# A change to a kernel

A Trainium2 kernel in raw Bass. Each change is traced through the code before it is run; then its result is given, and at the end why.

## The inputs

From the reference program:

~~~python
D_MODEL = 1024
BATCH = 1
SEQ = 512
DEPTH = 2
GRID_W = 64
Q_BLOCK = 128
ROPE_THETA = 10000.0
EPS = 1e-6
GQA_HEADS = 8
GQA_KV_HEADS = 2
GQA_GROUP = GQA_HEADS // GQA_KV_HEADS
GQA_HEAD_DIM = 64
GQA_WIDTH = GQA_HEADS * GQA_HEAD_DIM
GQA_KV_WIDTH = GQA_KV_HEADS * GQA_HEAD_DIM
MLA_HEADS = 8
MLA_Q_RANK = 256
MLA_KV_RANK = 128
MLA_NOPE_DIM = 64
MLA_ROPE_DIM = 32
MLA_V_DIM = 64
MLA_QK_DIM = MLA_NOPE_DIM + MLA_ROPE_DIM
MLA_WIDTH = MLA_HEADS * MLA_V_DIM
MIX_WIDTH = GQA_WIDTH + MLA_WIDTH
IN_SIZES = (GQA_WIDTH, GQA_KV_WIDTH, GQA_KV_WIDTH, MLA_Q_RANK, MLA_KV_RANK + MLA_ROPE_DIM)
IN_WIDTH = sum(IN_SIZES)
IN_OFFSETS = tuple(int(v) for v in np.cumsum(IN_SIZES)[:-1])
MEM_TOKENS = 256
MEM_HEADS = 4
MEM_HEAD_DIM = 128
MEM_WIDTH = MEM_HEADS * MEM_HEAD_DIM
N_EXPERTS = 16
EXPERT_FF = 512
EC_CAPACITY_FACTOR = 2
CHUNK = 64
D_MIX = D_MODEL
A_WIDTH = D_MIX // 4
A_HEADS = 4
A_HEAD_DIM = A_WIDTH // A_HEADS
A_BLOCK = 128
POOL_WINDOWS = (2, 4, 8, 16)
def setup_inputs(seed=0):
    out = dict(first_inputs(seed))
    for name, value in second_inputs(seed + 1).items():
        if name != "x":
            out[name + "_2"] = value
    return out
def setup_inputs(seed=0):
    import zlib
    import numpy as np
    out = dict(_drawn_inputs(seed))
    spreads = {}
    factors = {'ln_mem': 7.04, 'ln_mem_kv': 4.555, 'a_vnorm_g_2': 4.468, 'conv_b_2': 2.714}
    for name, (base, spread) in spreads.items():
        noise = np.random.default_rng([zlib.crc32(name.encode()), seed]).standard_normal(out[name].shape)
        drawn = base * np.exp(spread * noise) if base else spread * noise
        out[name] = __import__('jax').numpy.asarray(drawn.astype(out[name].dtype))
    for name, factor in factors.items():
        out[name] = (out[name] * factor).astype(out[name].dtype)
    return out
~~~

## The kernel

This version passes the check below. Parts that the changes do not touch are left out, as marked.

~~~python
from contextlib import ExitStack
import concourse.bass as bass
from concourse import mybir
F32 = mybir.dt.float32
F32R = mybir.dt.float32r
ALU = mybir.AluOpType
ACT = mybir.ActivationFunctionType
AX = mybir.AxisListType
EPS = 1e-6
KB = 1024
NT = 4
D = 1024
# ... lines 13 to 31 left out
    def mark(self, *keys):
        self.n += self.step
        for k in keys:
            self.val[k] = self.n
        return self.sem, self.step
    def point(self, *key):
        self.val[key] = self.n
    def at(self, *key):
        assert not self.strict or key in self.val, key
        return self.sem, self.val.get(key, 0)
    def free(self, b, n):
        return self.sem, self.val.get(("free", b, n), 0)
# ... lines 44 to 46 left out
    def wait_ge(self, sem, value):
        if self.seen.get(id(sem), 0) < value:
            self.eng.wait_ge(sem, value)
            self.seen[id(sem)] = value
# ... lines 51 to 56 left out
SEQ = dict(mix=(4, 0, 1, 2, 3, 5, 6, 7), mem=(0, 1, 2, 3))
POS = {kind: {p: i for i, p in enumerate(seq)} for kind, seq in SEQ.items()}
SQ_PAST = {0: 4, 5: 1, 6: 2, 7: 3}
class Order:
# ... lines 61 to 70 left out
    def do(self, *step):
        self.steps.append(step)
# ... lines 73 to 89 left out
    def load(self, after=None):
# ... lines 91 to 121 left out
    def fm(self, src, ns, N=512):
        i = self.chunk()
        u = self.take()
        self.do("fm", i, u, src, N)
        self.rel.add(i)
        if ns is not None:
            self.do("rs", ns, i, u, 128)
        return i, u
    def tm(self, src, K, ntile, out, before={}):
        us = [self.take() for _ in range(ntile)]
        for c in range(K // 2):
# ... lines 133 to 142 left out
            self.rel.add(i)
# ... lines 144 to 148 left out
    def om(self, src, K, h, out, before={}):
        us = [self.take() for _ in range(4)]
        for c in range(K // 2):
# ... lines 152 to 161 left out
            self.rel.add(i)
    def residual(self, ns):
        def go(f, u, key):
            self.do("add", (ns,), f, u, key)
# ... lines 166 to 174 left out
    def scale(self, ns, between=lambda: None):
# ... lines 176 to 188 left out
    def head(self, ns, s, scaled=True):
        two = [(self.chunk(), self.take()) for _ in range(2)]
        if ns == 6:
            self.u6 = self.take()
        for k in range(8):
            for i, u in two:
                self.do("fmk", i, u, s, k)
            if ns == 6:
                self.do("pstat", k, self.u6)
        self.rel |= {two[0][0], two[1][0]}
        def third():
            two.append(self.fm(s, None))
        self.scale(ns, third)
        if scaled:
            for i, u in two:
                self.do("rs", ns, i, u, 128)
        return two
    def spread(self, l, tile, then):
        def rows():
            rb, past = self.rb.pop(0)
# ... lines 209 to 216 left out
    def attention(self, kind, l, npair, nhead, nk, step):
# ... lines 218 to 229 left out
        def values(p, kt):
# ... lines 231 to 233 left out
            if kt == KT - 1:
                self.do("att_out", kind, l, p, ub[p])
                self.drop(ub[p])
                if kind == "mix":
# ... lines 238 to 260 left out
                self.do("oscale", l, g, u)
                self.drop(u)
                def fin(b2):
                    self.do("orow", l, g, b2)
                    if g == 0:
                        self.drop(b2)
                    def fin1(j):
                        self.do("y", l, g, j, b2)
                        if g == 0 and j < 3:
                            self.later.append(lambda: fin1(j + 1))
                        elif j < 3:
                            fin1(j + 1)
                        elif g == 1:
                            self.drop(b2)
                    fin1(0)
                self.spread(l, "o%d" % g, fin)
        self.later.append(sums if p == 7 else lambda: self.later.append(lambda: self.later.append(sums)))
    def mixer(self, l):
        s = ("mix", l)
# ... lines 280 to 290 stand in the diff
            def st1():
                u = self.take()
                self.do("stat", l, name, u)
                self.drop(u)
                def fin(b2):
                    self.do("lat", l, name, b2)
                    self.drop(b2)
                self.spread(l, name, fin)
            self.later.append(st1)
        proj("c0")
        proj("c1")
        i, u = self.fm(s, ns)
        lat("cq", ("c0", "c1"))
        proj("ckv")
        self.tick()
        lat("ck", ("ckv",))
        self.do("krope", l, u, i)
        self.drop(u)
        self.tick()
        def head_tile(tile):
            proj(tile)
            self.tick()
            def st1():
                u = self.take()
                self.do("stat", l, tile, u)
                self.drop(u)
                def st2(b2):
                    self.do("head_norm", l, tile, b2)
                    self.drop(b2)
                    def st3():
                        b3 = self.take()
                        self.do("head_rot", l, tile, b3)
                        self.drop(b3)
                        self.later.append(lambda: self.do("heads", l, tile))
                    self.later.append(st3)
                self.spread(l, tile, st2)
            self.later.append(st1)
        for t in ("k", "q0", "q1", "q2", "q3"):
            head_tile(t)
        i, u = self.fm(s, ns)
# ... lines 331 to 336 stand in the diff
            self.do("turn_v", l, u)
            self.drop(u)
        self.later.append(turn_v)
        i0, i1 = self.chunk(), self.chunk()
        for h in range(8):
            u = self.take()
            self.do("mq", l, h, u, i0, i1)
            self.drop(u)
            if h in (1, 4, 7):
                self.tick()
        self.rel |= {i0, i1}
        i = self.chunk()
        for p in range(4):
            u = self.take()
            self.do("mk", l, p, u, i)
            self.drop(u)
        self.tick()
        for m in range(NT):
# ... lines 355 to 357 left out
        self.rel.add(i)
        self.do("point", "latent", l)
        self.attention("mix", l, 8, 2, 512, 2)
# ... lines 361 to 368 left out
    def memory(self, l):
# ... lines 370 to 372 left out
        ns = 3 * l + 1
        def key(j):
            i, u = self.fm(("memkv", l), None, 256)
# ... lines 376 to 385 left out
        def query(j):
            i, u = self.fm(("mem", l), ns)
# ... lines 388 to 440 left out
    def moe(self, l):
# ... lines 442 to 453 left out
        i, u = self.fm(("moe", l), None)
# ... lines 455 to 535 left out
        def scatter(j):
            for f in range(8):
                u = self.take()
                self.do("scatter", l, j, f, u)
                self.do("add", ("e", l, j), f, u, ("scatter", l, j, f))
# ... lines 541 to 568 left out
    def mixer2(self, l):
        s = ("mix2", l)
        self.do("point", "mixer2", l)
        ns = 6 + 2 * l
        self.rb = [(2, ("n", ns))]
        self.do("m2_load", l)
        ready = self.head(ns, s)
# ... lines 576 to 582 left out
        def first():
            if ready:
                return ready.pop(0)
            i, u = self.fm(s, None)
            self.do("rs", ns, i, u, 128)
# ... lines 588 to 666 left out
        for n in range(8):
            i, u = self.fm(s, ns)
# ... lines 669 to 678 left out
        for n in range(6):
            i, u = self.fm(s, ns)
# ... lines 681 to 695 left out
    def ffn(self, l):
        s = ("ffn", l)
        ns = 7 + 2 * l
        self.do("point", "ffn", l)
        ready = self.head(ns, s, False)
        tiles = [(j, c) for j in range(22) for c in range(2)]
        self.held = []
        for n in range(len(tiles) + 4):
            if n < 44:
                if n > 2:
                    ready.append(self.fm(s, None))
            if 1 <= n <= 44:
                j, c = tiles[n - 1]
                i, u = ready[n - 1]
                self.do("rs", ns, i, u, 128)
                self.do("conv", l, j, c, u, i)
            if 2 <= n <= 45:
                j, c = tiles[n - 2]
                self.do("taps", l, j, c, ready[n - 2][1])
                self.drop(ready[n - 2][1])
# ... lines 716 to 776 left out
class Layout:
    def __init__(self, nc, ps, dram):
        self.ps, self.dram = ps, dram
        n = [0]
        def at(name, off, shape, dt=F32):
            n[0] += 1
            return nc.alloc_sbuf_tensor_at(f"{name}_{n[0]}", shape, dt, offset=B0 + off)
# ... lines 784 to 798 left out
        self.st = at("st", oc, [128, 256])
# ... lines 800 to 829 left out
        self.krope = A("krope", 34 * KB, [128, 512])
# ... lines 831 to 843 left out
        self.mk = at("mk", OH + 16 * KB, [128, 8, 512])
# ... lines 845 to 857 left out
        self.Pr, self.PT = {"mix": Pr, "mem": mPr}, {"mix": PT, "mem": mPT}
# ... lines 859 to 914 left out
        for l in range(2):
            for s in ("mix", "mem", "moe", "mix2", "ffn"):
# ... lines 917 to 922 left out
    def pair(self, kind, l, p, h):
# ... lines 924 to 931 left out
        return [(self.mq[:, j, :], self.mk[:, j, :])], lambda kt: self.vm[:, kt, 64 * j:64 * j + 64], 96 ** -0.5
# ... lines 933 to 941 left out
STAT = dict(cq=(("c0", "c1"), 16, 1, 1.0 / 256), ck=(("ckv",), 20, 1, 1.0 / 128), k=(("k",), 24, 2, 1.0 / 64))
STAT |= {f"q{j}": ((f"q{j}",), 32 + 8 * j, 2, 1.0 / 64) for j in range(4)}
COL = {n: s[1:3] for n, s in STAT.items()} | {"o0": (16, 1), "o1": (20, 1)} | {f"r{p}": (32, 2) for p in range(4)}
NHEAD = dict(mix=2, mem=1)
NKEY = dict(mix=512, mem=256)
VEC0 = {"mix": "ln_mix", "memkv": "ln_mem_kv", "mem": "ln_mem", "moe": "ln_ffn"}
SRC = {0: ("mix", 0), 1: ("mem", 0), 2: ("moe", 0), 3: ("mix", 1), 4: ("mem", 1), 5: ("moe", 1), 6: ("mix2", 0),
# ... lines 949 to 958 left out
def vec1(M, l, n, k=0):
    c = l * NV1 + V1[n][0] + k
    return M.vecs[:, c:c + 1]
def vec2(M, l, n, k=0):
# ... lines 963 to 969 left out
def pe_program(eng, S, M, steps):
# ... lines 971 to 986 left out
    for name, *a in steps:
# ... lines 988 to 1007 left out
        elif name == "fmk":
# ... lines 1009 to 1019 left out
            if k == 7:
                t.then_inc(*S.pe.mark(("w", i), ("fm", i)))
# ... lines 1022 to 1030 left out
        elif name == "nstat":
            ns, u = a
            o = claim(u)
            q.wait_ge(*S.pool.at("nacc", ns, 6 if SRC[ns][0] == "moe" else 7))
            parts = [M.nacc]
            if SRC[ns][0] == "moe":
# ... lines 1037 to 1050 left out
        elif name == "fm":
# ... lines 1052 to 1062 left out
            t.then_inc(*S.pe.mark(("w", i), ("fm", i)))
# ... lines 1064 to 1102 left out
        elif name == "stat":
            l, tile, u = a
            tiles, col, n, mul = STAT[tile]
# ... lines 1106 to 1111 left out
            t.then_inc(*S.pe.mark(("stat", l, tile)))
# ... lines 1113 to 1126 left out
        elif name == "turn_v":
# ... lines 1128 to 1130 left out
            for m in range(NT):
                t = pe.transpose(o[:, m * 128:(m + 1) * 128], M.PT["mix"][0][:, 0, m * 128:(m + 1) * 128], M.ident)
# ... lines 1133 to 1147 left out
        elif name == "mk":
# ... lines 1149 to 1158 left out
            t.then_inc(*S.pe.mark(("mk", l, p)))
# ... lines 1160 to 1165 left out
            pe.matmul(o, ah, lo, start=False, stop=False)
            t = pe.matmul(o, al, h, start=False, stop=True)
            t.then_inc(*S.pe.mark(("vm", l, m), ("w", i)))
        elif name == "scores":
            kind, l, n, u = a
            i, r = divmod(n, NHEAD[kind] * NT)
            p = SEQ[kind][i]
            h, qt = divmod(r, NT)
            terms, v, scale = M.pair(kind, l, p, h)
            o = claim(u)[:, 0:NKEY[kind]]
            if p < 4:
                q.wait_ge(*S.act.at("heads", l, "k"))
                q.wait_ge(*S.dve.at("heads", l, "k"))
                q.wait_ge(*S.act.at("heads", l, f"q{p}"))
                q.wait_ge(*S.dve.at("heads", l, f"q{p}"))
            else:
                g = 2 * (p - 4) + h
                q.wait_ge(*S.act.at("mq", l, g))
# ... lines 1184 to 1190 stand in the diff
        elif name == "turn_p":
            kind, l, n, u = a
            o = claim(u)
            Pr = M.Pr[kind][n % 4]
            q.wait_ge(*S.dve.at("share", kind, l, n))
            for kt in range(NKEY[kind] // 128):
                t = pe.transpose(o[:, kt * 128:(kt + 1) * 128], Pr[:, kt * 128:(kt + 1) * 128], M.ident)
            t.then_inc(*S.pe.mark(("turn_p", kind, l, n)))
        elif name == "mscores":
            l, d, u = a
            p, qd = divmod(d, 2)
            o = claim(u)
            q.wait_ge(*S.act.at("mem_q", l, p))
            q.wait_ge(*S.act.at("mem_k", l, p))
            for i in range(2):
                c = qd * 256 + i * 128
                t = pe.matmul(o[:, i * 256:(i + 1) * 256], M.qT[:, p, c:c + 128], M.kT[:, p, :], start=True, stop=True)
            t.then_inc(*S.pe.mark(("mscores", l, d)))
# ... lines 1209 to 1442 left out
def act_program(eng, S, M, steps):
# ... lines 1444 to 1446 left out
    for name, *a in steps:
# ... lines 1448 to 1455 left out
        elif name == "prep":
            ns, k = a
            src = SRC[ns]
# ... lines 1459 to 1475 left out
        elif name == "feat":
            (s, l), us, ntile, k0 = a
            N = ntile * 128
            q.wait_ge(*S.pe.at("point", "attended", l))
            q.wait_ge(*S.dve.at("point", "attended", l))
            q.wait_ge(*S.pool.at("point", "attended", l))
            for k, u in enumerate(us, k0):
                q.wait_ge(*S.pe.at("feat", s, l, k))
                copy(M.acts[s, l][k][0][:, 0:N], M.ps[u[0]][:, 0:N], ("hi", (s, l), k), scale=gain(M, s, l, k))
        elif name == "close":
            m, h, u, i = a
            q.wait_ge(*S.dve.at("close", m, h))
            b = M.ps[u[0]]
            ac.activation(b[:, :], M.xt[:, m, h * 512:(h + 1) * 512], ACT.Square, scale=1.0 / 32.0,
                          accum_out=M.st[:, 4 * h + m:4 * h + m + 1]).then_inc(
                *S.act.mark(("ss", 10, m, h), ("free",) + u))
        elif name == "xt":
            m, half, u = a
            q.wait_ge(*S.pe.at("xt", m, half))
            copy(M.xt[:, m, half * 512:half * 512 + 512], M.ps[u[0]][:, :], ("xt", m, half), ("free",) + u)
# ... lines 1496 to 1502 stand in the diff
                q.wait_ge(*S.pe.at("stat", l, past))
            copy(M.raw[s][:, :], M.ps[u[0]][:, :], ("raw", l, tile))
            copy(M.sq[s][:, :], M.ps[u[0]][:, :], ("proj", l, tile), ("free",) + u, f=ACT.Square)
        elif name == "lat":
            l, t, u = a
            for i, tile in enumerate(STAT[t][0]):
                q.wait_ge(*S.dve.at("lat", l, t, i))
                hi = (M.cqh if t == "cq" else M.ckh)[:, i, :]
                copy(hi, M.tmp[i][:, :], ("hi", (t, l), i))
        elif name == "krope":
            l = a[0]
            q.wait_ge(*S.dve.at("krope", l))
            copy(M.krope[96:128, :], M.krope[64:96, :], ("krope", l))
        elif name == "heads":
            l, tile = a
            q.wait_ge(*S.dve.at("head_rot", l, tile))
            raw = M.raw[SLOT[tile]]
            for g in range(2):
# ... lines 1521 to 1526 left out
        elif name == "vT":
            l, u, i = a
            q.wait_ge(*S.dve.at("rs", i))
            copy(M.PT["mix"][0][:, 0, :], M.ps[u[0]][:, :], ("vT", l), ("free",) + u)
# ... lines 1531 to 1538 left out
        elif name == "mk":
            l, p, u, i = a
            q.wait_ge(*S.pe.at("mk", l, p))
            copy(M.mk[0:64, 2 * p, :], M.ps[u[0]][0:64, :], ("mk", l, p), ("free",) + u)
# ... lines 1543 to 1548 left out
        elif name == "scores":
            kind, l, n, u = a
            i, r = divmod(n, NHEAD[kind] * NT)
            scale = M.pair(kind, l, SEQ[kind][i], r // NT)[2]
            c = 64 + 4 * (n % 8)
            q.wait_ge(*S.dve.at("ng", kind, l, n))
            if n >= 4:
                q.wait_ge(*S.pe.at("turn_p", kind, l, n - 4))
            elif kind == "mix" and n == 2:
                q.wait_ge(*S.dve.at("krope", l))
            nk = NKEY[kind]
            copy(M.Pr[kind][n % 4][:, :], M.ps[u[0]][:, 0:nk], ("exp", kind, l, n), ("free",) + u, f=ACT.Exp,
                 bias=M.st[:, c + 1:c + 2], scale=scale, accum_out=M.st[:, c + 2:c + 3])
        elif name == "turn_p":
            kind, l, n, u = a
            g, qt, KT = n // NT, n % NT, NKEY[kind] // 128
            PT = M.PT[kind]
            q.wait_ge(*S.pe.at("turn_p", kind, l, n))
            if g >= len(PT):
                q.wait_ge(*S.pe.at("values", kind, l, SEQ[kind][(g - len(PT)) // NHEAD[kind]]))
# ... lines 1569 to 1574 stand in the diff
            l, d, u = a
            c = 64 + 8 * (d % 4)
            q.wait_ge(*S.dve.at("mng", l, d))
            if d > 1:
                q.wait_ge(*S.pe.at("mturn", l, d - 2))
            for i in range(2):
                copy(M.Pr["mem"][d % 2][:, i, :], M.ps[u[0]][:, i * 256:(i + 1) * 256], ("mexp", l, d), ("free",) + u,
                     f=ACT.Exp, bias=M.st[:, c + 2 + i:c + 3 + i], scale=128 ** -0.5,
                     accum_out=M.st[:, c + 4 + i:c + 5 + i])
        elif name == "mturn":
            l, d, u = a
            p, qd = divmod(d, 2)
            q.wait_ge(*S.pe.at("mturn", l, d))
            if p > 2:
                q.wait_ge(*S.pe.at("values", "mem", l, p - 3))
            copy(M.PT["mem"][p % 3][:, :, qd * 256:(qd + 1) * 256], M.ps[u[0]][:, :].rearrange("p (k q) -> p k q", k=2),
                 ("PT", "mem", l, d), ("free",) + u)
        elif name == "att_out":
# ... lines 1593 to 1598 left out
            copy(M.oT[:, POS["mix"][p], :], M.ps[u[0]][:, :], ("oT", l, p))
# ... lines 1600 to 1611 left out
        elif name == "y":
# ... lines 1613 to 1615 left out
            q.wait_ge(*S.pe.at("values", "mix", l, 4 * g + 3))
# ... lines 1617 to 1623 left out
        elif name == "mem_k":
            l, j, u, i = a
            q.wait_ge(*S.pe.at("fm", i))
# ... lines 1627 to 1632 left out
        elif name == "mem_q":
            l, j, u, i = a
            q.wait_ge(*S.dve.at("rs", i))
            copy(M.qT[:, j, :], M.ps[u[0]][:, :], ("mem_q", l, j), ("free",) + u)
        elif name == "logits":
            l, u, i = a
            q.wait_ge(*S.pe.at("fm", i))
# ... lines 1640 to 1686 left out
        elif name == "gelu_v":
            l, j, u, i = a
            q.wait_ge(*S.dve.at("rs", i))
            all_before(q, S, "mixer2", l)
            copy(M.v[:, j, :], M.ps[u[0]][:, :], ("gelu_v", l, j), ("free",) + u, f=ACT.Gelu_apprx_tanh)
        elif name == "xb":
            l, j, u, i = a
            q.wait_ge(*S.dve.at("rs", i))
# ... lines 1695 to 1709 left out
        elif name == "qk":
            l, n, u, i = a
            q.wait_ge(*S.dve.at("rs", i))
# ... lines 1713 to 1743 left out
        elif name == "silu_g":
            l, j, u, i = a
            q.wait_ge(*S.dve.at("rs", i))
            copy(M.g[:, j, :], M.ps[u[0]][:, :], ("tanh_g", l, j), f=ACT.Tanh, scale=0.5)
        elif name == "gelu_u":
            l, j, u, i = a
            q.wait_ge(*S.dve.at("rs", i))
# ... lines 1751 to 1753 left out
        elif name == "conv":
# ... lines 1755 to 1761 left out
            q.wait_ge(*S.dve.at("rs", i))
# ... lines 1763 to 1774 left out
def pool_program(eng, S, M, steps):
    q, gp = Queue(eng), eng
    def after_own():
        if S.pool.n:
            q.wait_ge(S.pool.sem, S.pool.n)
    def power(o, n, *keys):
        after_own()
        gp.tensor_tensor(o, o, M.mhalf[:, 0:n], ALU.pow).then_inc(*S.pool.mark(*keys))
    def row_scale(ns, m):
# ... lines 1784 to 1786 left out
        after_own()
        gp.tensor_scalar(o, M.st[:, m:m + 1], EPS, M.st[:, 4 + m:5 + m], ALU.add, ALU.add).then_inc(*S.pool.mark())
# ... lines 1789 to 1791 left out
    for name, *a in steps:
# ... lines 1793 to 1796 left out
        elif name == "prep":
            ns, k = a
            if ns == 6 or k == 0 or k == 7 and SRC[ns][0] == "moe":
# ... lines 1800 to 1803 left out
            after_own()
            gp.tensor_tensor(M.nacc[:, :], (M.nsq[0] if k == 1 else M.nacc)[:, :], M.nsq[k % 2][:, :], ALU.add).then_inc(
# ... lines 1806 to 1809 left out
            power(M.st[:, 0:4], 4, ("npow", ns))
        elif name == "nstat6":
            for part, c in ((0, 0), (1, 4)):
                q.wait_ge(*S.dve.at("nstat6", part))
                power(M.st[:, c:c + 4], 4, ("npow6", part))
        elif name == "stat":
            l, tile, u = a
            q.wait_ge(*S.dve.at("stat", l, tile))
            col, n = COL[tile]
            power(M.st[:, col:col + NT * n], NT * n, ("pow", l, tile))
        elif name == "oscale":
            l, g, u = a
            q.wait_ge(*S.dve.at("oscale", l, g))
            power(M.st[:, 16 + 4 * g:20 + 4 * g], 4, ("pow", l, "o%d" % g))
        elif name == "head_rot":
            l, tile, u = a
            q.wait_ge(*S.dve.at("head_norm", l, tile))
            q.wait_ge(*S.pe.at("rot", l, tile))
            q.wait_ge(*S.rope.at("rope", l))
# ... lines 1829 to 1842 stand in the diff
                q.wait_ge(*S.act.at("hi", ("y", l), j))
                after_own()
                gp.tensor_tensor(M.ygl[:, j, :], M.tmp[j % 2][:, :], f(M.ygh[:, j, :]), ALU.subtract).then_inc(
                    *S.pool.mark(("lo", ("y", l), j)))
        elif name == "mem_rows":
            l, = a
            for m in range(2):
                c = M.st[:, 12 + m:13 + m]
                q.wait_ge(*S.act.at("mj", l, m))
                after_own()
                gp.tensor_scalar(c, c, EPS, None, ALU.add).then_inc(*S.pool.mark())
                power(c, 1, ("mem_scale", l, m))
        elif name == "softmax0":
            l, u = a
            all_before(q, S, "moe", l)
            after_own()
            gp.memset(M.ones[:, :], 1.0).then_inc(*S.pool.mark(("ones", l)))
        elif name == "m2_zero":
            l, = a
            q.wait_ge(*S.pe.at("nturn", 6 + 2 * l, int(l == 0)))
            for t in M.xb + M.ps2:
                after_own()
                gp.memset(t[:, 0:16], 0.0).then_inc(*S.pool.mark(("edges", l)))
            for s in S.sgu:
                q.wait_ge(*s.at("sgu", l))
            after_own()
            gp.memset(M.sg[64:128, :, 0:64], 0.0).then_inc(*S.pool.mark(("sg_zero", l)))
# ... lines 1870 to 1877 left out
def sp_program(eng, S, M, steps):
    q, sp = Queue(eng), eng
    for name, *a in steps:
        if name == "start":
            for m in range(NT):
                sp.dma_start(M.xn[:, m, :], M.dram["x"][m * 128:(m + 1) * 128, :]).then_inc(*S.x_in[m].mark(("x_in",)))
        elif name == "load":
            i, after = a
            if i >= NSTAGE:
                q.wait_ge(*S.whi.at("w", i - NSTAGE))
                q.wait_ge(*S.wlo.at("w", i - NSTAGE))
            if after:
                q.wait_ge(*S.pe.at("e", *after[1:]))
            sp.dma_start(M.stage[i % NSTAGE][:, :], M.dram["wpk"][i]).then_inc(*S.stage[i % NSTAGE].mark(("load", i)))
        elif name == "start2":
            for i, t in enumerate((M.cosg, M.sing, M.mcs)):
                sp.dma_start(t[:, :], M.dram["rope1"][i]).then_inc(*S.rope.mark(("rope", 0)))
            sp.dma_start(M.lng[:, :], M.dram["fing"][0, 0:1, :].rearrange("a (k p) -> p (a k)", p=128),
                         allow_slow_non_contiguous=True).then_inc(
                *S.fing.mark(("fing", 0)))
        elif name == "mem_load":
            l, = a
            all_before(q, S, "attended", l)
# ... lines 1901 to 1906 stand in the diff
            for i in (0, 1, 2, 9, 10, 11, 12):
                sp.dma_start(M.slots[l][i][:, :], M.expert(l, i)).then_inc(*S.slot[i].mark(("e", l, i)))
        elif name == "eload":
            l, i, after = a
            if after[0] == "start":
                all_before(q, S, "moe", l)
            elif after[0] == "split":
                q.wait_ge(*S.whi.at("w", after[1]))
                q.wait_ge(*S.wlo.at("w", after[1]))
            elif after[0] == "chunk":
                q.wait_ge(*S.pe.at("e", l, after[1]))
            elif after[0] == "router":
                q.wait_ge(*S.pe.at("point", "router", l))
            elif after[0] == "turned":
                q.wait_ge(*S.pe.at("point", "turned", l))
                q.wait_ge(*S.act.at("point", "turned", l))
                q.wait_ge(*S.dve.at("point", "turned", l))
            sp.dma_start(M.slots[l][i % NS][:, :], M.expert(l, i)).then_inc(*S.slot[i % NS].mark(("e", l, i)))
        elif name == "rope_load":
            l, = a
            q.wait_ge(*S.pe.at("e", l, 174))
            for i, t in enumerate((M.cosg, M.sing)):
                sp.dma_start(t[:, :], M.dram[("rope1", "rope2")[l]][i]).then_inc(*S.rope.mark(("rope", l + 1)))
        elif name == "m2_load":
# ... lines 1931 to 1933 left out
            sp.dma_start(M.sg[:, :, :], s[l, :, 0:512].rearrange("p (h t) -> p h t", h=4)).then_inc(
                *S.sgu[0].mark(("sgu", l)))
            sp.dma_start(M.bias[:, :, :], s[l, :, 512:768].rearrange("p (h t) -> p h t", h=2)).then_inc(
                *S.sgu[1].mark(("sgu", l)))
            sp.dma_start(M.bw[:, :, :], s[l, :, 768:1024].rearrange("p (h t) -> p h t", h=2)).then_inc(
                *S.sgu[2].mark(("sgu", l)))
            sp.dma_start(M.icnt[:, :, :], M.dram["pool"][:, 0:1024].rearrange("p (h t) -> p h t", h=2)).then_inc(
                *S.pool_in[0].mark(("pool", l)))
            sp.dma_start(M.B64[:, :], M.dram["pool"][:, 1024:1152]).then_inc(*S.pool_in[1].mark(("pool", l)))
            sp.dma_start(M.dt[:, :, :], M.dram["dtab"]).then_inc(*S.dtab.mark(("dtab", l)))
        elif name == "fg_load":
            q.wait_ge(*S.act.at("hi", ("inner", 1), 21))
            q.wait_ge(*S.dve.at("lo", ("inner", 1), 21))
            sp.dma_start(M.fg[:, :], M.dram["fing"][1]).then_inc(*S.fing.mark(("fing", 1)))
        elif name == "final":
            m, = a
            q.wait_ge(*S.dve.at("final", m))
            sp.dma_start(M.dram["out"][m * 128:(m + 1) * 128, :], M.xn[:, m, :]).then_inc(*S.out[m].mark(("out",)))
# ... lines 1952 to 1954 left out
def dve_program(eng, S, M, steps):
# ... lines 1956 to 1958 left out
    def stt(o, a, s, b, op0, op1, *keys):
        ve.scalar_tensor_tensor(out=o, in0=a, scalar=s, in1=b, op0=op0, op1=op1).then_inc(*S.dve.mark(*keys))
    def ts(o, a, s1, op0, *keys, s2=None, op1=None):
        if op1 is None:
            ve.tensor_scalar(o, a, s1, None, op0).then_inc(*S.dve.mark(*keys))
        else:
            ve.tensor_scalar(o, a, s1, s2, op0, op1).then_inc(*S.dve.mark(*keys))
    def after_own():
        q.wait_ge(S.dve.sem, S.dve.n)
    def share(kind, l, n):
# ... lines 1969 to 1971 left out
        ts(P, P, M.st[:, c + 3:c + 4], ALU.mult, ("share", kind, l, n))
# ... lines 1973 to 1976 left out
    def mshare(l, d):
# ... lines 1978 to 1980 left out
        after_own()
        for i in range(2):
            P = M.Pr["mem"][d % 2][:, i, :]
            ts(P, P, M.st[:, c + 6 + i:c + 7 + i], ALU.mult, ("mshare", l, d))
    q.wait_ge(*S.c0.at("c0"))
    q.wait_ge(*S.vec.at("vec"))
    for name, *a in steps:
        if name == "point":
            S.dve.point("point", *a)
        elif name == "x_copy":
            k, u = a
            q.wait_ge(*S.pe.at("x_turn", k))
            ve.tensor_copy(M.x[:, k, :], M.ps[u[0]][:, :]).then_inc(*S.dve.mark(("x", 0, k), ("free",) + u))
        elif name == "low":
            ns, k = a
            src = SRC[ns]
            hi, lo = M.acts[src][k]
            q.wait_ge(*S.act.at("hi", src, k))
            q.wait_ge(*S.dve.at("x", ns, k))
            stt(lo, M.x[:, k, :], gain(M, *src, k), f(hi), ALU.mult, ALU.subtract, ("lo", src, k))
        elif name == "rs":
            ns, i, u, rows = a
            b = M.ps[u[0]][0:rows, :]
            q.wait_ge(*S.pe.at("fm", i))
            q.wait_ge(*S.act.at("R", ns, 0))
            tt(b, b, M.R[ns][0:rows, :], ALU.mult, ("rs", i))
# ... lines 2007 to 2012 stand in the diff
            two = M.ps[u[0]][:, 0:8].rearrange("p (m n) -> p m n", n=2)
            q.wait_ge(*S.pe.at("nacc", 6, 7))
            ts(M.st[:, 0:4], two[:, :, 0], 1.0 / 1024, ALU.mult, ("nstat6", 0), s2=EPS, op1=ALU.add)
            q.wait_ge(*S.pool.at("npow6", 0))
            tt(M.st[:, 4:8], M.st[:, 0:4], M.st[:, 0:4], ALU.mult)
            after_own()
            tt(M.st[:, 4:8], M.st[:, 4:8], two[:, :, 1], ALU.mult, ("free",) + u)
            after_own()
            ts(M.st[:, 4:8], M.st[:, 4:8], 1.0 / 1024, ALU.mult, ("nstat6", 1), s2=EPS, op1=ALU.add)
            q.wait_ge(*S.pool.at("npow6", 1))
            tt(M.st[:, 8:12], M.st[:, 0:4], M.st[:, 4:8], ALU.mult, ("rows6",))
        elif name == "nrows":
            ns, = a
            if ns == 6:
                q.wait_ge(*S.dve.at("rows6"))
            else:
                q.wait_ge(*S.pool.at("npow", ns))
            for part, c in ((0, 8), (1, 0)) if ns == 6 else ((0, 0),):
                r = M.nacc if part else M.nrow
                ve.tensor_copy(r[:, :].rearrange("p (a f) -> p a f", a=NT),
                               M.st[:, c:c + NT].unsqueeze(2).to_broadcast([128, NT, 128])).then_inc(
# ... lines 2034 to 2050 left out
        elif name == "feat":
            (s, l), us, ntile, k0 = a
            N = ntile * 128
            for k, u in enumerate(us, k0):
                hi, lo = M.acts[s, l][k]
                q.wait_ge(*S.act.at("hi", (s, l), k))
                stt(lo[:, 0:N], M.ps[u[0]][:, 0:N], gain(M, s, l, k), f(hi[:, 0:N]), ALU.mult, ALU.subtract,
                    ("lo", (s, l), k), ("free",) + u)
        elif name == "add":
# ... lines 2060 to 2064 left out
            if ns[0] == "e" and ns[2] == 7:
                keys = [("x", 3 * ns[1] + 3, k)]
            else:
                keys = [("x",) + ns + (k,)]
            tt(o, o, M.ps[u[0]][:, :], ALU.add, ("free",) + u, *keys)
        elif name == "close":
            m, h, u, i = a
            q.wait_ge(*S.pe.at("tm", i, m))
            q.wait_ge(*S.act.at("xt", m, h))
            o = M.xt[:, m, h * 512:(h + 1) * 512]
            tt(o, o, M.ps[u[0]][:, :], ALU.add, ("close", m, h))
        elif name == "lnf":
            k, = a
            o = M.x[:, k, :]
            q.wait_ge(*S.act.at("R", 6, 1))
            q.wait_ge(*S.dve.at("lo", ("mix2", 0), k))
            q.wait_ge(*S.act.at("nsq", 6, k))
            stt(o, o, M.lng[:, k:k + 1], M.R0[:, :], ALU.mult, ALU.mult, ("lnf", k))
        elif name == "stat":
# ... lines 2084 to 2091 stand in the diff
            q.wait_ge(*S.pe.at("turned", l, ("cq", "ck")[g]))
            ts(M.st[:, 16 + 4 * g:20 + 4 * g], M.ps[u[0]][:, 0:4], 1.0 / 512, ALU.mult, ("oscale", l, g), ("free",) + u,
               s2=EPS, op1=ALU.add)
        elif name == "rows":
            l, tile, rb, past = a
            col, n = COL[tile]
            q.wait_ge(*S.pool.at("pow", l, tile))
            if past:
                q.wait_ge(*S.pe.at("turned", *past))
            r = M.tmp[4 + rb] if rb < 2 else M.t2[2]
            ve.tensor_copy(r[:, :].rearrange("p (a f) -> p a f", a=NT * n),
                           M.st[:, col:col + NT * n].unsqueeze(2).to_broadcast([128, NT * n, 128 // n])).then_inc(
                *S.dve.mark(("rows", l, tile)))
        elif name == "lat":
            l, t, u = a
            q.wait_ge(*S.pe.at("turned", l, t))
            tiles = STAT[t][0]
            for i, tile in enumerate(tiles):
                q.wait_ge(*S.act.at("raw", l, tile))
# ... lines 2111 to 2116 left out
                stt(M.tmp[i][:, :], M.raw[SLOT[tile]][:, :], vec1(M, l, "mla_q" if t == "cq" else "mla_kv", i),
# ... lines 2118 to 2121 left out
        elif name == "krope":
            l, u, i = a
            q.wait_ge(*S.dve.at("rs", i))
            q.wait_ge(*S.rope.at("rope", l))
            tt(M.tmp[2][64:96, :], M.ps[u[0]][96:128, :], M.mcs[96:128, :], ALU.mult)
            tt(M.krope[64:96, :], M.ps[u[0]][64:96, :], M.mcs[64:96, :], ALU.mult, ("free",) + u)
            after_own()
            tt(M.krope[64:96, :], M.krope[64:96, :], M.tmp[2][64:96, :], ALU.add, ("krope", l))
        elif name == "head_norm":
# ... lines 2131 to 2134 left out
            stt(r, r, vec1(M, l, "kn" if tile == "k" else "qn"), M.ps[u[0]][:, :], ALU.mult, ALU.mult,
                ("head_norm", l, tile), ("free",) + u)
        elif name == "head_rot":
# ... lines 2138 to 2143 left out
            after_own()
            tt(M.raw[s][:, :], M.raw[s][:, :], M.sq[s][:, :], ALU.add, ("head_rot", l, tile))
# ... lines 2146 to 2162 left out
        elif name == "mk":
            l, p, u, i = a
            q.wait_ge(*S.pe.at("mk", l, p))
            ve.tensor_copy(M.mk[0:64, 2 * p + 1, :], M.ps[u[0]][64:128, :]).then_inc(
                *S.dve.mark(("mk", l, p), ("free",) + u))
        elif name == "scores":
# ... lines 2169 to 2181 left out
            ts(M.st[:, c + 1:c + 2], M.st[:, c:c + 1], -scale, ALU.mult, ("ng", kind, l, n))
        elif name == "mscores":
# ... lines 2184 to 2190 left out
            after_own()
            ts(M.st[:, c + 2:c + 4], M.st[:, c:c + 2], -128 ** -0.5, ALU.mult, ("mng", l, d))
# ... lines 2193 to 2202 left out
        elif name == "y":
            l, g, j, u = a
            i = 4 * g + j
            if g == 0:
                q.wait_ge(*S.act.at("orow", l))
                rs = M.raw[2][:, :]
# ... lines 2209 to 2212 left out
                q.wait_ge(*S.dve.at("krope", l))
            else:
                q.wait_ge(*S.pe.at("turned", l, "o1"))
                rs = M.ps[u[0]][:, :]
# ... lines 2217 to 2225 left out
            stt(M.tmp[j % 2][:, :], M.oT[:, POS["mix"][i], :], vec1(M, l, "on", i), rs, ALU.mult, ALU.mult, *keys)
# ... lines 2227 to 2229 left out
        elif name == "mem_rows":
            l, = a
            for m in range(2):
                q.wait_ge(*S.pool.at("mem_scale", l, m))
                ts(M.mj[:, m, :], M.mx[:, m, :], M.st[:, 12 + m:13 + m], ALU.mult, ("mj", l, m))
        elif name == "softmax0":
# ... lines 2236 to 2240 left out
            after_own()
            tt(M.lg[:, :, :], v, M.st[:, 16:20].unsqueeze(2).to_broadcast([128, 4, 16]), ALU.subtract, ("free",) + u)
            after_own()
            q.wait_ge(*S.pool.at("npow", 3 * l + 2))
            tt(M.lg[:, :, :], M.lg[:, :, :], M.st[:, 0:4].unsqueeze(2).to_broadcast([128, 4, 16]), ALU.mult, ("lg", l))
            ve.tensor_tensor_scan(M.upto[:, :], M.one.to_broadcast([128, 128]), M.ident, 0.0, ALU.mult, ALU.add).then_inc(
                *S.dve.mark(("upto", l)))
        elif name == "softmax1":
            l, u = a
            q.wait_ge(*S.act.at("exp", l))
            ve.tensor_reduce(M.st[:, 20:24], M.lg[:, :, :], AX.X, ALU.add).then_inc(*S.dve.mark())
            after_own()
            ve.reciprocal(M.st[:, 24:28], M.st[:, 20:24]).then_inc(*S.dve.mark())
            after_own()
            tt(M.aff[:, :, :], M.lg[:, :, :], M.st[:, 24:28].unsqueeze(2).to_broadcast([128, 4, 16]), ALU.mult, ("aff", l))
        elif name == "topk":
# ... lines 2257 to 2260 left out
            for r in range(8):
                after_own()
                ve.max(M.m8[:, :], w).then_inc(*S.dve.mark())
                after_own()
# ... lines 2265 to 2268 left out
            ts(M.mask[:, :, :], M.ps[u2[0]][:, 0:64].rearrange("p (m e) -> p m e", m=4), 0.0, ALU.is_lt, ("mask", l),
# ... lines 2270 to 2275 left out
        elif name == "select":
# ... lines 2277 to 2281 left out
            for m in range(NT):
                pb = M.posT[:, m, 4 * g:4 * g + 4].unsqueeze(2).to_broadcast([128, 4, 64])
                tt(M.Sel[:, m, :].rearrange("p (e s) -> p e s", e=4), pb, M.iota.unsqueeze(1).to_broadcast([128, 4, 64]),
                   ALU.is_equal, ("select", l, g, m))
        elif name == "affr":
# ... lines 2287 to 2289 left out
            rs = M.st[:, 0:4].unsqueeze(2).to_broadcast([128, 4, 8])
            q.wait_ge(*S.dve.at("aff", l))
            ve.tensor_copy(ap[:, :, :, 0], aff).then_inc(*S.dve.mark())
            ts(M.affr[:, :, :, 4], rs, 0.5, ALU.mult)
            after_own()
            tt(ap[:, :, :, 1], aff, f(ap[:, :, :, 0]), ALU.subtract)
            stt(M.affr[:, :, :, 5], rs, 0.5, f(M.affr[:, :, :, 4]), ALU.mult, ALU.subtract, ("affr", l))
        elif name == "gate":
# ... lines 2298 to 2304 left out
            for e in range(2):
                r = slice(64 * e, 64 * e + 64)
                ve.tensor_reduce(M.st[r, 32 + c:33 + c], M.ps[u[0]][r, 2 * e:2 * e + 2], AX.X, ALU.add).then_inc(
                    *S.dve.mark())
            h = M.st[:, 36 + c:37 + c]
            ve.tensor_reduce(h, M.ps[u[0]][:, 4:6], AX.X, ALU.add).then_inc(*S.dve.mark(("free",) + u))
            after_own()
            ts(M.st[:, 40 + c:41 + c], h, h, ALU.mult, ("gate", l, j), s2=2.0, op1=ALU.mult)
        elif name == "act":
            l, j, G, U = a
            q.wait_ge(*S.act.at("th", l, j))
            stt(M.th[:, :], M.th[:, :], 1.0, M.ps[G[0]][:, :], ALU.add, ALU.mult, ("free",) + G)
            after_own()
# ... lines 2318 to 2320 left out
            stt(M.hact[:, :], M.th[:, :], M.st[:, 40 + j % 4:41 + j % 4], M.ps[U[0]][:, :], ALU.mult, ALU.mult,
                ("hact", l, j), ("free",) + U)
        elif name == "yout":
# ... lines 2324 to 2329 left out
            stt(M.Yl[j % 2][:, o], M.ps[u[0]][:, :], M.st[:, 32 + j % 4:33 + j % 4], f(M.Yh[j % 2][:, o]), ALU.mult,
                ALU.subtract, ("Yl", l, j, h), ("free",) + u)
        elif name == "g_stat":
            l, u = a
            q.wait_ge(*S.pe.at("g_stat", l))
            ts(M.st[:, 16:20], M.ps[u[0]][:, 0:4], 1.0 / 256, ALU.mult, ("g_stat", l), ("free",) + u, s2=EPS, op1=ALU.add)
        elif name == "g_rows":
# ... lines 2337 to 2339 left out
            ts(M.vtok[:, m, :], M.ps[u[0]][:, 0:256], M.st[:, 16 + m:17 + m], ALU.mult, ("vtok", l, m), ("free",) + u)
        elif name == "g_mix":
# ... lines 2342 to 2344 left out
            stt(M.v[:, j, :].rearrange("p (m t) -> p m t", m=4), M.ps[u[0]][:, :].rearrange("p (m t) -> p m t", m=4),
                vec2(M, l, "a_vnorm", j), M.bias[:, j, :].unsqueeze(1).to_broadcast([128, 4, 128]), ALU.mult, ALU.add,
                ("g_mix", l, j), ("free",) + u)
        elif name == "means":
# ... lines 2349 to 2356 left out
            tt(w[:, W], X[:, W], X[:, 15:527], ALU.add)
            after_own()
            if j == 0:
                tt(c[64:128, W], w[64:128, W], w[64:128, 14:526], ALU.add)
                after_own()
                ve.tensor_copy(c[0:64, W], w[0:64, W]).then_inc(*S.dve.mark())
            else:
                tt(c[:, W], w[:, W], w[:, 14:526], ALU.add)
                after_own()
                tt(w[:, W], c[:, W], c[:, 12:524], ALU.add)
                after_own()
                tt(c[64:128, W], w[64:128, W], w[64:128, 8:520], ALU.add)
                after_own()
                ve.tensor_copy(c[0:64, W], w[0:64, W]).then_inc(*S.dve.mark())
            after_own()
            tt(c[:, W], c[:, W], M.icnt[:, j, :], ALU.mult)
            after_own()
            tt(c[:, W], c[:, W], X[:, W], ALU.subtract, ("means", l, j))
        elif name == "rot2":
# ... lines 2376 to 2385 left out
            after_own()
            tt(dst, dst, r[:, :], ALU.add, ("rot2", l, n))
# ... lines 2388 to 2407 left out
        elif name == "r_stat":
# ... lines 2409 to 2412 left out
            ts(M.st[:, 32:40], M.ps[u[0]][:, 0:8], 1.0 / 64, ALU.mult, ("r_stat", l, p), ("free",) + u, s2=EPS, op1=ALU.add)
        elif name == "r_scaled":
# ... lines 2415 to 2417 left out
            stt(i0, i0, vec2(M, l, "c_norm", p), M.ps[u[0]][:, :], ALU.mult, ALU.mult, ("free",) + u)
            after_own()
            q.wait_ge(*S.dve.at("silu_g", l, p))
            stt(M.g[:, p, :], i0, 0.5, M.g[:, p, :], ALU.mult, ALU.mult, ("r_scaled", l, p))
# ... lines 2422 to 2428 left out
        elif name == "silu_g":
            l, j, u, i = a
            q.wait_ge(*S.act.at("tanh_g", l, j))
            stt(M.g[:, j, :], M.g[:, j, :], 1.0, M.ps[u[0]][:, :], ALU.add, ALU.mult, ("silu_g", l, j), ("free",) + u)
# ... lines 2433 to 2437 left out
        elif name == "taps":
# ... lines 2439 to 2441 left out
            stt(dst[:, 1:512], b[:, 0:511], vec2(M, l, "conv_w", 44 + t), dst[:, 1:512], ALU.mult, ALU.add)
            after_own()
            stt(dst[:, 2:512], b[:, 0:510], vec2(M, l, "conv_w", t), dst[:, 2:512], ALU.mult, ALU.add,
                ("conv", l, j, c), ("free",) + u)
        elif name == "inner":
# ... lines 2447 to 2450 left out
            stt(cg, th, 1.0, cg, ALU.add, ALU.mult)
            after_own()
            stt(cg, cg, 0.5, cv, ALU.mult, ALU.mult, ("gated", l, j))
# ... lines 2454 to 2459 left out
        elif name == "final":
# ... lines 2461 to 2464 left out
            stt(M.xn[:, m, :], M.xt[:, m, :], M.st[:, 8 + m:9 + m], M.fg[:, :], ALU.mult, ALU.mult, ("final", m))
def build(nc, x_in, mem_in, wpk, wg, wu, wd, vecs_in, c0_in, rope1_in, rope2_in, dtab_in, pool_in, sgu_in,
          fing_in, out):
    with ExitStack() as ctx:
        sems = []
        def signal(name, step=1):
            s = Signal(ctx.enter_context(nc.semaphore(name)), step)
            sems.append(s)
            return s
        S = Semaphores(signal)
        ps = [ctx.enter_context(nc.psum_tensor(f"ps{i}", [128, 512], F32)) for i in range(8)]
        M = Layout(nc, ps, dict(x=x_in, mem=mem_in, wpk=wpk, wg=wg, wu=wu, wd=wd, vecs=vecs_in, c0=c0_in, rope1=rope1_in,
                                rope2=rope2_in, dtab=dtab_in, pool=pool_in, sgu=sgu_in, fing=fing_in, out=out))
# ... lines 2478 to 2488 left out
        def _(e):
            act_program(e, S, M, steps)
        @block.vector
        def _(e):
            dve_program(e, S, M, steps)
        @block.gpsimd
        def _(e):
            pool_program(e, S, M, steps)
        @block.sync
        def _(e):
            sp_program(e, S, M, steps)
class Semaphores:
    def __init__(self, signal):
        self.pe, self.act, self.dve, self.pool = (signal(f"{e}_done") for e in ("pe", "act", "dve", "pool"))
        self.whi, self.wlo = signal("w_high"), signal("w_low")
        self.c0, self.vec = signal("const_in", 16), signal("vecs_in", 16)
        self.x_in = [signal(f"x_in{m}", 16) for m in range(NT)]
        self.out = [signal(f"out{m}", 16) for m in range(NT)]
# ... lines 2507 to 2512 stand in the diff
def _consts(np):
    c0 = np.zeros((128, NC0), np.float32)
    c0[:, C_ID:C_ID + 128] = np.eye(128)
    R = np.zeros((128, 128), np.float32)
    for b in (0, 64):
        for i in range(32):
            R[b + i, b + i + 32] = -1.0
            R[b + i + 32, b + i] = 1.0
    c0[:, C_RT:C_RT + 128] = R.T
    c0[0:64, C_B64] = 1.0
    c0[64:128, C_B64 + 1] = 1.0
    c0[:, C_ONE] = 1.0
    c0[:, C_IOTA:C_IOTA + 64] = np.arange(1, 65)
    c0[:, C_MH:C_MH + 16] = -0.5
    t = np.arange(512)
    def axial(rot):
        ad = rot // 2
        inv = (np.float32(10000.0) ** (-np.arange(0, ad, 2, dtype=np.float32) / np.float32(ad))).astype(np.float32)
        row, col = (t // 64).astype(np.float32), (t % 64).astype(np.float32)
        return np.concatenate([row[:, None] * inv, col[:, None] * inv], axis=1).astype(np.float32)
# ... lines 2533 to 2561 left out
    I = {k: np.asarray(v) for k, v in inputs.items()}
# ... lines 2563 to 2638 left out
~~~

## The check

Each version is built for the chip and then run in the instruction-level simulator with its race detector on. The run must end, and the outputs must be finite and agree with the reference within bounds. A version can fail by a data race, a semaphore race, a deadlock, NaN or inf, wrong values, a read of memory that it has not written, or a refusal by the build. The simulator fills memory that was never written with NaN and refuses most reads of bytes that still belong to an earlier tile.

## Change 1, to the kernel above

~~~diff
--- before.py
+++ after.py
@@ -280,11 +280,11 @@
         self.do("point", "mixer", l)
         self.rb = [(0, ("n", 3 * l)), (1, ("n", 3 * l))]
         ns = 3 * l
-        ready = self.head(ns, s)
+        ready = self.head(ns, s, False)
         if l == 0:
             self.do("lng")
         def proj(tile):
-            i, u = ready.pop(0) if ready else self.fm(s, ns)
+            i, u = ready.pop(0) if ready else self.fm(s, None)
             self.do("proj", l, tile, u, i)
             self.drop(u)
         def lat(name, tiles):
@@ -331,6 +331,7 @@
         self.do("vT", l, u, i)
         self.drop(u)
         self.do("point", "hdone", l)
+        self.do("mk_rope", l)
         self.tick()
         def turn_v():
             u = self.take()
@@ -1184,7 +1185,7 @@
                 q.wait_ge(*S.dve.at("mq", l, g))
                 q.wait_ge(*S.act.at("mk", l, p - 4))
                 q.wait_ge(*S.dve.at("mk", l, p - 4))
-                q.wait_ge(*S.pool.at("mk", l, g))
+                q.wait_ge(*S.mk[p - 4].at("mk", l))
             for i, (x, k) in enumerate(terms):
                 t = pe.matmul(o, x[:, qt * 128:(qt + 1) * 128], k, start=i == 0, stop=i == len(terms) - 1)
             t.then_inc(*S.pe.mark(("scores", kind, l, n)))
@@ -1496,7 +1497,7 @@
         elif name == "proj":
             l, tile, u, i = a
             s = SLOT[tile]
-            q.wait_ge(*S.dve.at("rs", i))
+            q.wait_ge(*S.pe.at("fm", i))
             past = {"q1": "cq", "q2": "cq", "q3": "ck"}.get(tile)
             if past:
                 q.wait_ge(*S.dve.at("lat", l, past))
@@ -1569,6 +1570,8 @@
             elif kind == "mix" and g == 2:
                 q.wait_ge(*S.pe.at("point", "latent", l))
                 q.wait_ge(*S.pool.at("point", "latent", l))
+                for m in range(4):
+                    q.wait_ge(*S.mk[m].at("mk", l))
             copy(PT[g % len(PT)][:, :, qt * 128:(qt + 1) * 128],
                  M.ps[u[0]][:, 0:NKEY[kind]].rearrange("p (k q) -> p k q", k=KT), ("PT", kind, l, n), ("free",) + u)
         elif name == "mscores":
@@ -1829,14 +1832,6 @@
             after_own()
             r = M.raw[SLOT[tile]][:, :]
             gp.tensor_tensor(r, r, M.cosg[:, :], ALU.mult).then_inc(*S.pool.mark(("head_cos", l, tile)))
-        elif name == "mk":
-            l, p, u, i = a
-            for h in (2 * p, 2 * p + 1):
-                q.wait_ge(*S.act.at("krope", l))
-                q.wait_ge(*S.dve.at("krope", l))
-                q.wait_ge(*S.pe.at("point", "hdone", l))
-                after_own()
-                gp.tensor_copy(M.mk[64:128, h, :], M.krope[64:128, :]).then_inc(*S.pool.mark(("mk", l, h)))
         elif name == "y":
             l, g, j, u = a
             if g == 0:
@@ -1901,6 +1896,14 @@
             for m in range(2):
                 sp.dma_start(M.mx[:, m, :], M.dram["mem"][m * 128:(m + 1) * 128, :]).then_inc(
                     *S.mem_in[m].mark(("mem", l)))
+        elif name == "mk_rope":
+            l, = a
+            q.wait_ge(*S.act.at("krope", l))
+            q.wait_ge(*S.dve.at("krope", l))
+            q.wait_ge(*S.pe.at("point", "hdone", l))
+            for p in range(4):
+                sp.dma_start(M.mk[64:128, 2 * p:2 * p + 2, :],
+                             M.krope[64:128, :].unsqueeze(1).to_broadcast([64, 2, 512])).then_inc(*S.mk[p].mark(("mk", l)))
         elif name == "early":
             l, = a
             all_before(q, S, "memory", l)
@@ -2007,6 +2010,8 @@
         elif name == "nstat":
             ns, u = a
             q.wait_ge(*S.pe.at("nstat", ns))
+            if SRC[ns][0] == "mix":
+                ts(M.st[:, 4:8], M.ps[u[0]][:, 0:4], EPS / 1024, ALU.mult, ("eps", ns), s2=EPS * EPS, op1=ALU.add)
             ts(M.st[:, 0:4], M.ps[u[0]][:, 0:4], 1.0 / 1024, ALU.mult, ("nstat", ns), ("free",) + u, s2=EPS, op1=ALU.add)
         elif name == "nstat6":
             u, = a
@@ -2084,8 +2089,10 @@
             l, tile, u = a
             tiles, col, n, mul = STAT[tile]
             q.wait_ge(*S.pe.at("stat", l, tile))
-            ts(M.st[:, col:col + NT * n], M.ps[u[0]][:, 0:NT * n], mul, ALU.mult, ("stat", l, tile), ("free",) + u, s2=EPS,
-               op1=ALU.add)
+            q.wait_ge(*S.dve.at("eps", 3 * l))
+            o, x = (t.rearrange("p (m n) -> p m n", n=n) for t in (M.st[:, col:col + NT * n], M.ps[u[0]][:, 0:NT * n]))
+            stt(o, x, mul, M.st[:, 4:8].unsqueeze(2).to_broadcast([128, NT, n]), ALU.mult, ALU.add, ("stat", l, tile),
+                ("free",) + u)
         elif name == "oscale":
             l, g, u = a
             q.wait_ge(*S.pe.at("osum", l, 4 * g + 3))
@@ -2507,6 +2514,7 @@
         self.stage = [signal(f"stage_in{i}", 16) for i in range(NSTAGE)]
         self.slot = [signal(f"expert_in{i}", 16) for i in range(NS)]
         self.rope, self.fing, self.dtab = signal("rope_in", 16), signal("fing_in", 16), signal("dtab_in", 16)
+        self.mk = [signal(f"key_rope{p}", 16) for p in range(4)]
         self.mem_in = [signal(f"mem_in{m}", 16) for m in range(2)]
         self.sgu = [signal(f"sgu_in{m}", 16) for m in range(3)]
         self.pool_in = [signal(f"pool_in{m}", 16) for m in range(2)]
~~~

### Trace

**1. The diff, hunk by hunk.**
- `mixer`: `head(ns, s, False)`, and `proj` falls back to `self.fm(s, None)`. No "rs" step for the eight projection tiles c0, c1, ckv, k, q0..q3.
- A new step `mk_rope` after the point `hdone`.
- PE `scores`, p >= 4: the wait on Pool's mk mark becomes one on `S.mk[p - 4]`.
- ACT `proj`: waits for PE "fm" instead of DVE "rs".
- ACT `turn_p`, mix, g == 2: four added waits on `S.mk`.
- Pool `mk` removed: eight copies krope -> mk[64:128].
- SP `mk_rope`: three waits, then four DMAs, two heads each.
- DVE `nstat`: for mix, writes `st[:, 4:8]`.
- DVE `stat`: a `stt` with `st[:, 4:8]` broadcast replaces the constant EPS.
- Four new semaphores of step 16.

**2. Arithmetic without rs.** Let raw be the unscaled product and r = (ms+EPS)^-0.5. Before, the normalised value was r·raw / sqrt(r²·mean(raw²)+EPS). Dividing by r gives raw / sqrt(mean(raw²)+EPS·(ms+EPS)). The new `ts` computes sum·EPS/1024 + EPS², which is EPS·ms+EPS². The sum has the same scale as in the unchanged line, which uses `1.0 / 1024`. The formula is exact.

**3. Does any consumer still need scaled data?** The projection tiles go to `lat`, `head_norm` and their stats, all of them normalised. The krope tile and the v tile keep `self.fm(s, ns)` and hence their "rs". In `head`, the `if scaled` loop covers all three ready tiles; with False none is scaled, as for the later ones from `fm(s, None)`. No mixture arises.

**4. Shapes in `stat`.** Tile c (n=1): st[:, 16:20] and PSUM 0:4, viewed as [128,4,1]. Tile k (n=2): st[:, 24:32] and PSUM 0:8 as [128,4,2]; q3: st[:, 56:64]. `st[:, 4:8].unsqueeze(2)` broadcasts to [128,4,n], so token block m picks column 4+m, matching the (m n) order that `rows` uses. One input is PSUM and one SBUF, and the output is in SBUF at partition 0. That is legal, since the Trainium skill's PSUM page allows one PSUM tensor input on VectorE.

**5. Is `st[:, 4:8]` written and kept?** Key ("eps", ns) with ns 0 and 3, and `at("eps", 3 * l)` asks for 0 and 3. `SRC[0]` and `SRC[3]` are "mix". The DVE waits on its own mark, so the same-engine read after write is closed. The printed users of columns 4 to 7 are nstat6, `close` and Pool's `row_scale`, all outside the two mix phases. Within the phase, stats use 16..63 and scores use 64 up. Bank freeing in `nstat` stays on the second `ts`, after the first reader in queue order.

**6. ACT `proj` now starts earlier: is something still in use?** PSUM: "fm" is PE's completion mark on the last matmul of that tile. The raw copy and the square both read it, and the second frees it; no DVE access to that bank remains. So there is no bank conflict through a leftover rs.

**7. M.raw and M.sq at reuse.** For q1, q2 and q3 the waits on DVE "lat" and PE "stat" remain, covering both readers of the old slots. For the first use in layer 1, the removed rs wait carried DVE progress. The tile's matmuls consume the hi/lo activations, whose "lo" marks come from DVE after the moe adds. Pool progress was carried through R. `head` queues the whole of `scale` before any `proj` step, and the chain for R needs `npow` and the turn. The exact ACT R lines and the aliasing of raw are left out; nothing printed shows a surviving reader.

**8. Steps reaching later engines.** `head_norm` changes raw in place after the row scales, which need `stat`, which needs the square. The raw copy precedes the square on ACT. The order survives without rs.

**9. The DMA operands.** Destination `mk[64:128, 2p:2p+2, :]` is [64,2,512], with dim 0 stepping partitions and 1024 contiguous elements per row. The source is [64,512] with a zero step over 2. The Trainium skill's DMA page permits a repeating source and forbids only a repeating destination. Pairs 0..3 cover heads 0..7. krope and mk show no differing dtype: krope is read and written by DVE without the `f` view used on rounded tiles. Both sides are SBUF, and no cast appears.

**10. Order before the DMA.** krope[64:96] is DVE's mark and krope[96:128] is ACT's copy; both are waited. The old contents of mk belong to PE's reads before `hdone`, also waited. These are exactly the three waits of the removed Pool block. Its `after_own` only ordered Pool with itself, and no Pool writer of that range is printed. ACT and DVE write mk[0:64] only, a disjoint half.

**11. Order after the DMA.** PE scores for p = 4..7 wait `S.mk[0..3]`, each covering two heads: g = 2(p-4)+h. The value is 16 in layer 0 and 32 in layer 1. krope may be overwritten by PT[2]; `turn_p` at g == 2 used the Pool latent point for that, and now also waits for all four DMAs. Other overlays come after "attended", by which PE has passed all four waits.

**12. Can increments mix?** Each semaphore has one DMA per layer, with its full count waited. SP issues layer 1 only after ACT krope and PE hdone of layer 1, both behind their layer 0 waits in queue order. Thus increments 17..32 cannot meet a wait for 16.

**13. Can SP hang the weight stream?** SP blocks at `mk_rope` until hdone. The step follows the v chunk's load, krope and vT in the list. Everything hdone needs comes from earlier steps, with loads already issued. Later loads are delayed only. PE's first wait on `S.mk[0]` is at sequence index 5 (p = 4 stands first, at index 0, in SEQ["mix"]). Correction: it is at index 0, still far behind hdone in the list, so no cycle forms.

**14. Names.** SP marks ("mk", l), and both readers ask for ("mk", l) on the new signals. Pool's old mark has no printed reader left. The build and dry-run lines are left out, but the signals are created through the same `signal`.

**15. Weighing.** No fault follows from the printed lines. The riskiest access is the DMA reading krope beside PT[2], closed by `q.wait_ge(*S.mk[m].at("mk", l))`. Next is the earlier write of raw, whose aliasing is unseen but which remains behind PE's matmuls. The forecast is a pass.

Verdict before the run: it passes the check (chance of passing: 80 in 100).

### Result

The version passed the check. It also gave the right result on a Trainium2 chip.

## Why change 1 passed

A near version failed with a data race:

~~~text
RaceCondition: Single-core race (core 0)
WRITE(PT2_81_129) without proper synchronization with prior op READ(krope_50_98) that updates key_rope1 to 16, but this WRITE only waited on key_rope1 >= 0. The prior op is SDMA packets on HWDGE queue of SP (qSPDynamicHW) engines 0,1,2,3,4,5,6,7,8,9,10,11,12,13,14,15 (#27 on engine 0).
Prior Instruction I-20692 :  SP DMACopy out=[dt.float32@mk_76_124_set+263168:[[4096, 64], [512, 2], [1, 512]]] in=[dt.float32@krope_50_98_set+32768:[[512, 64], [0, 2], [1, 512]]] queue=qSPDynamicHW mode=Copy oob_is_err=True cce_op=AluOpType.bypass single_packet=False ant_dge_precooked=False  update:S[key_rope1]+=16
[cut]
~~~

From that version to this one:

~~~diff
--- before.py
+++ after.py
@@ -1571,4 +1571,6 @@
                 q.wait_ge(*S.pe.at("point", "latent", l))
                 q.wait_ge(*S.pool.at("point", "latent", l))
+                for m in range(4):
+                    q.wait_ge(*S.mk[m].at("mk", l))
             copy(PT[g % len(PT)][:, :, qt * 128:(qt + 1) * 128],
                  M.ps[u[0]][:, 0:NKEY[kind]].rearrange("p (k q) -> p k q", k=KT), ("PT", kind, l, n), ("free",) + u)
~~~

The weakest place is the reuse of `M.krope` bytes. The message shows that `PT2` shares bytes with `krope`; the allocation of PT is not printed.

In the kernel before the change, Pool read `krope`, and `q.wait_ge(*S.pool.at("point", "latent", l))` held back ACT's write of PT[2]. After the change SP's DMAs read `krope`, and a Pool wait says nothing about them. What keeps the change right is `q.wait_ge(*S.mk[m].at("mk", l))` for all four m before that write.

The near version differs only by lacking that loop. Its error names the pair: a write of `PT2` against the DMA read of `krope` that raises `key_rope1`, with the wait at 0. The destination offset fits p = 1: 263168 = 64 · 4096 + 1024.

That `key_rope1` is named rather than semaphore 0 is likely due to the order. PT[2] is first written at g = 2, n = 8, pair p = 0 at index 1. By then PE has passed the `S.mk[0]` wait for p = 4 at index 0, but none of the other three, which belong to p = 5, 6, 7.

The rule comes from the message and the DMA skill page: the full count of a DMA's own semaphore shows that the DMA is complete, and a lower count of it does not. No chip run of the near version is shown.

The trace in hindsight. The forecast was right. Step 11 decided it: it named PT[2] over `krope` and the four waits that order it. The near version's message settles that overlap, which the trace took from the added waits since the layout is left out.

One false statement, in step 13: "at sequence index 5". In `mix=(4, 0, 1, 2, 3, 5, 6, 7)`, p = 4 is at index 0, as the same step then says. Step 11's claim on other overlays after "attended" and step 7's on reuse of raw rested on left-out lines; the pass shows no race there in the simulator.

To carry over. When a copy moves from a compute engine to DMAs, find every later writer of the source's bytes and check that it is ordered behind each DMA's completion, by its own wait or through another engine's, since the old engine's wait no longer covers the read and consumers may have waited for only some of the DMAs.
